# A change to a kernel

A Trainium2 kernel in Tile. Each change is traced through the code before it is run; then its result is given, and at the end why.

## The inputs

From the reference program:

~~~python
D_MODEL = 1024
BATCH = 1
SEQ = 1024
DEPTH = 1
N_META = 16
BLOCK_Q = 128
SB_HEADS = 8
SB_HEAD_DIM = 64
SB_WIDTH = SB_HEADS * SB_HEAD_DIM
DSA_HEADS = 8
DSA_HEAD_DIM = 64
DSA_WIDTH = DSA_HEADS * DSA_HEAD_DIM
IDX_HEADS = 8
IDX_DIM = 64
TOPK_MAX = 256
REL_BUCKETS = 32
REL_MAX_DIST = 128
LN_EPS = 1e-5
DEEPNORM_ALPHA = (2.0 * DEPTH) ** 0.25
DEEPNORM_BETA = (8.0 * DEPTH) ** -0.25
COLS = [SB_WIDTH, SB_WIDTH, SB_WIDTH, SB_WIDTH,
        DSA_WIDTH, DSA_HEAD_DIM, DSA_HEAD_DIM, DSA_WIDTH,
        IDX_HEADS * IDX_DIM, IDX_DIM, IDX_HEADS,
        D_MODEL, D_MODEL]
IN_COLS = sum(COLS)
kernel_name = "hybrid_stickbreak_dsa_gated"
_drawn_inputs = setup_inputs
def setup_inputs(seed: int = 0) -> dict:
    key = jax.random.key(seed)
    ks = jax.random.split(key, 16)
    f32 = jnp.float32
    n = lambda k, shape, s: (jax.random.normal(k, shape, f32) * s).astype(f32)
    return {
        "x": n(ks[0], (BATCH, SEQ, D_MODEL), 1.0),
        "meta_tokens": n(ks[1], (N_META, D_MODEL), 1.0),
        "ln_in_g": 1.0 + n(ks[2], (D_MODEL,), 0.02),
        "ln_in_b": n(ks[3], (D_MODEL,), 0.02),
        "rel_bias": n(ks[4], (REL_BUCKETS, DSA_HEADS), 0.5),
        "w_in": n(ks[5], (DEPTH, D_MODEL, IN_COLS), D_MODEL ** -0.5),
        "b_gate": n(ks[6], (DEPTH, 2 * D_MODEL), 0.02),
        "idx_kn_g": 1.0 + n(ks[7], (DEPTH, IDX_DIM), 0.02),
        "idx_kn_b": n(ks[8], (DEPTH, IDX_DIM), 0.02),
        "w_pa": n(ks[9], (DEPTH, SB_WIDTH, D_MODEL), SB_WIDTH ** -0.5 * DEEPNORM_BETA),
        "w_pb": n(ks[10], (DEPTH, DSA_WIDTH, D_MODEL), DSA_WIDTH ** -0.5 * DEEPNORM_BETA),
        "w_o": n(ks[11], (DEPTH, D_MODEL, D_MODEL), D_MODEL ** -0.5 * DEEPNORM_BETA),
        "ln_g": 1.0 + n(ks[12], (DEPTH, D_MODEL), 0.02),
        "ln_b": n(ks[13], (DEPTH, D_MODEL), 0.02),
    }
def setup_inputs(seed=0):
    import zlib
    import numpy as np
    out = dict(_drawn_inputs(seed))
    spreads = {}
    factors = {'meta_tokens': 8.0,
     'ln_in_g': 2.77,
     'ln_in_b': 2.962,
     'rel_bias': 8.0,
     'b_gate': 8.0,
     'idx_kn_g': 8.0,
     'idx_kn_b': 8.0,
     'w_pb': 4.227,
     'ln_g': 2.892,
     'ln_b': 2.747}
    for name, (base, spread) in spreads.items():
        noise = np.random.default_rng([zlib.crc32(name.encode()), seed]).standard_normal(out[name].shape)
        drawn = base * np.exp(spread * noise) if base else spread * noise
        out[name] = __import__('jax').numpy.asarray(drawn.astype(out[name].dtype))
    for name, factor in factors.items():
        out[name] = (out[name] * factor).astype(out[name].dtype)
    return out
~~~

## The kernel

This version passes the check below.

~~~python
from contextlib import ExitStack
import concourse.bass as bass
import concourse.tile as tile
from concourse import mybir
from concourse._compat import with_exitstack
from concourse.masks import make_identity
F32 = mybir.dt.float32
F32R = mybir.dt.float32r
BF16 = mybir.dt.bfloat16
I32 = mybir.dt.int32
I16 = mybir.dt.int16
U16 = mybir.dt.uint16
AF = mybir.ActivationFunctionType
ALU = mybir.AluOpType
AX = mybir.AxisListType
PSUM = bass.MemoryType.PSUM
DRAM = bass.MemoryType.DRAM
D = 1024
KT = 8
NM = 16
S = 1024
T = S + NM
NB = 8
TOPK = 256
EPS = 1e-5
ALPHA = 2.0 ** 0.25
WI_SCALE = 8 ** -0.5 * 64 ** -0.5
FILL = -3.4028234663852886e38
BIG = 1e30
NBW = 400
NF = 127 + NBW
MM = 1.0 / 2400
TR = 0.107
HT0 = 0.5
Q_A, K_A, V_A, Z_A, Q_B, KV_B, Z_B, QI, KI, GA, GB = 0, 4, 8, 12, 16, 20, 21, 25, 29, 30, 38
N_WT = 46
def w_in_starts():
    st = [128 * i for i in range(25)]
    st += [3200 + 128 * i for i in range(4)]
    st += [3712]
    st += [3784 + 128 * i for i in range(16)]
    return st
def weave(*parts):
    live = [[g, max(total, 1e-6), a, b, 0.0] for g, total, a, b in parts]
    while live:
        p = min(live, key=lambda q: q[2] + (q[3] - q[2]) * q[4] / q[1])
        c = next(p[0], None)
        if c is None:
            live.remove(p)
        else:
            p[4] += c
class Feed:
    def __init__(self, gen):
        self.gen, self.owed = gen, 0.0
    def take(self, amount):
        self.owed += amount
        while self.owed > 1e-9:
            c = next(self.gen, None)
            if c is None:
                return
            self.owed -= c
            yield c
    def rest(self):
        yield from self.gen
def run(gen):
    for _ in gen:
        pass
def key_chunks(j):
    lk = T - 128 * j
    k0 = 128 * j
    parts = {1040: [256, 512, 272], 912: [400, 512], 784: [272, 512], 656: [256, 400],
             528: [256, 272], 400: [400], 272: [272], 144: [144]}[lk]
    out = []
    for n in parts:
        if n < 256:
            out.append((k0 - (256 - n), 256, 256 - n))
        else:
            out.append((k0, n, 0))
        k0 += n
    return out
def off(j):
    return sum(T - 128 * i for i in range(j))
@with_exitstack
def layer_kernel(ctx: ExitStack, tc: tile.TileContext, x, meta, g_col, b_col, g_row, b_row, rel,
                 w_in, bgate, kn_g, kn_b, w_pa, w_pb, w_o, ln_g, ln_b, onehot, out):
    nc = tc.nc
    cst = ctx.enter_context(tc.tile_pool(name="cst", bufs=1))
    sb = ctx.enter_context(tc.tile_pool(name="sb", bufs=1))
    ps = ctx.enter_context(tc.tile_pool(name="ps", bufs=1, space=PSUM))
    dr = ctx.enter_context(tc.tile_pool(name="dr", bufs=1, space=DRAM))
    A, G, SY = nc.scalar, nc.gpsimd, nc.sync
    BUFS = dict(hT=8, wr=2, wh=4, wl=4, sm=4, sm2=8)
    pools = {}
    def open_pool(name, side="left", **bufs):
        pool = tc.tile_pool(name=name, bufs=1, reuse_waits="tile", side=side)
        p = pool.__enter__()
        for t, n in bufs.items():
            BUFS[t] = n
            pools[t] = p
        return pool, p
    def sbt(shape, dt, tag, name):
        return pools.get(tag, sb).tile(shape, dt, name=name, tag=tag, bufs=BUFS[tag])
    PSB = dict(pj=2, z=2, tr=2, pv=2)
    wk_pool, _ = open_pool("wk", sq=6, A=2, at=2, atl=2, yt=1, gs=1)
    def after(ins, name):
        if name is not None:
            tc.add_manual_dep(ins.ins, name,
                              mybir.DependencyInfo(mybir.DependencyClass.NoSync, mybir.DependencyReason.DATA),
                              reason="program order")
    last_pe = [None]
    def pin(ins):
        after(ins, last_pe[0])
        last_pe[0] = ins.ins.name
    class Vector:
        mode, last = "free", None
        def __getattr__(self, op):
            def call(*args, **kw):
                ins = getattr(nc.vector, op)(*args, **kw)
                if self.mode != "free":
                    after(ins, self.last)
                if self.mode != "behind":
                    self.last = ins.ins.name
                return ins
            return call
    V = Vector()
    def mm(*args, **kw):
        pin(nc.tensor.matmul(*args, **kw))
    def tp(*args):
        pin(nc.tensor.transpose(*args))
    def pst(tag, name):
        return ps.tile([128, 512], F32, name=name, tag=tag, bufs=PSB[tag])
    def f(ap):
        return ap.bitcast(F32)
    ident = cst.tile([128, 128], F32, name="ident")
    make_identity(nc, ident)
    ident_h = cst.tile([128, 128], BF16, name="ident_h")
    V.tensor_copy(ident_h, ident)
    not_before = cst.tile([128, 128], BF16, name="not_before")
    V.memset(not_before, -30000.0)
    G.affine_select(not_before, not_before, [[-1, 128]], ALU.is_ge, 0.0, base=0, channel_multiplier=1)
    gc = cst.tile([128, KT], F32, name="gc")
    bc = cst.tile([128, KT], F32, name="bc")
    bg = cst.tile([128, 16], F32, name="bg")
    kg = cst.tile([128, 1], F32, name="kg")
    kb_ = cst.tile([128, 1], F32, name="kb_")
    tailm = cst.tile([128, 1], F32, name="tailm")
    st_all = cst.tile([128, NB + 1, 2], F32, name="st_all")
    def rstd_of(var, dst, tmp):
        V.tensor_scalar(tmp, var, EPS, None, op0=ALU.add)
        A.activation(dst, tmp, AF.Sqrt)
        V.reciprocal(dst, dst)
        y2 = sbt(list(dst.shape), F32, "sm2", "y2")
        V.tensor_tensor(y2, dst, dst, ALU.mult)
        V.tensor_tensor(y2, y2, tmp, ALU.mult)
        V.tensor_scalar(y2, y2, -0.5, 1.5, op0=ALU.mult, op1=ALU.add)
        V.tensor_tensor(dst, dst, y2, ALU.mult)
    def moments(src, n, mv):
        s6 = sbt([128, 2, 6], F32, "sm", "s6")
        for hh in range(2):
            V.bn_stats(s6[:n, hh, :], src[:, 512 * hh:512 * hh + 512])
        V.bn_aggr(mv[:n], s6[:n])
    hT = [sbt([128, 2, T], F32R, "hT", f"hT{k}") for k in range(KT)]
    def load_w(src):
        out_ = []
        for i in range(2):
            raw = sbt([128, 512], F32, "wr", "wraw")
            SY.dma_start(raw, src[:, 512 * i:512 * i + 512])
            hi = sbt([128, 512], F32R, "wh", "whi")
            lo = sbt([128, 512], F32R, "wl", "wlo")
            A.activation(hi, raw, AF.Copy)
            G.tensor_tensor(lo, raw, f(hi), ALU.subtract)
            out_.append((hi, lo))
        return out_
    Q_CH = [(0, 0, 512), (1, 512, 512)]
    K_CH = [(0, 0, 348), (1, 348, 346), (2, 694, 346)]
    def projections(items):
        W, posts = {}, []
        for it in items[:2]:
            if it[0] not in W:
                W[it[0]] = load_w(w_in[it[0]])
            yield 0.0
        for i, (wt, chunks, evac, post) in enumerate(items):
            left = [it[0] for it in items[i:]]
            if wt not in W:
                W[wt] = load_w(w_in[wt])
            if len({n_ for n_ in left if n_ in W}) < 2:
                for n_ in left:
                    if n_ not in W:
                        W[n_] = load_w(w_in[n_])
                        break
            for ci, c0, n in chunks:
                p = pst("pj", "pj")
                for k in range(KT):
                    hi, lo = W[wt][k // 4]
                    wk = slice(128 * (k % 4), 128 * (k % 4) + 128)
                    mm(p[:, :n], hi[:, wk], hT[k][:, 0, c0:c0 + n], start=(k == 0), stop=False)
                    mm(p[:, :n], hi[:, wk], hT[k][:, 1, c0:c0 + n], start=False, stop=False)
                    mm(p[:, :n], lo[:, wk], hT[k][:, 0, c0:c0 + n], start=False, stop=(k == KT - 1))
                    yield 3 * n * MM
                    if k == 3 and posts:
                        yield from posts.pop(0)()
                evac(ci, c0, n, p)
            if post:
                posts.append(post)
        while posts:
            yield from posts.pop(0)()
    SQ, SK, VS, SIL = {}, {}, {}, {}
    def q_item(wt, scale, key, chunks=Q_CH):
        def evac(ci, c0, n, p):
            a = sbt([128, 2, 512], F32R, "A", "aq")
            A.activation(a[:, 0], p, AF.Copy, scale=scale)
            V.scalar_tensor_tensor(a[:, 1], p, scale, f(a[:, 0]), op0=ALU.mult, op1=ALU.subtract)
            SQ[key, ci] = []
            for h in range(2):
                t = sbt([128, 2, 512], F32R, "sq", "sq")
                for o in (0, 64):
                    SY.dma_start(f(t[o:o + 64]), f(a[64 * h:64 * h + 64]))
                SQ[key, ci].append(t)
        return wt, chunks, evac, None
    def k_item(wt, key, rows, extra=None, post=None):
        def evac(ci, c0, n, p):
            if ci == 0:
                SK[key] = [sbt([128, T], F32R, "sk", "sk") for _ in rows]
            cs = slice(c0, c0 + n)
            for t, r in zip(SK[key], rows):
                A.activation(t[0:64, cs], p[r:r + 64, :n], AF.Copy)
                V.tensor_tensor(t[64:128, cs], p[r:r + 64, :n], f(t[0:64, cs]), ALU.subtract)
            if extra:
                extra(ci, c0, n, p)
        return wt, K_CH, evac, post
    def v_tiles(vt, rows, dsts, flips):
        ph, pl = [0 if not fl else 64 for fl in flips], [64 if not fl else 0 for fl in flips]
        for t0, nt in ((0, 4), (4, 4)):
            p = pst("tr", "vtr")
            for i in range(nt):
                tp(p[:, 128 * i:128 * i + 128], vt[:, 128 * (t0 + i):128 * (t0 + i) + 128], ident)
            p3 = p.rearrange("p (t d) -> p t d", t=4)
            for r, dst, a, b in zip(rows, dsts, ph, pl):
                A.activation(dst[:, t0:t0 + nt, a:a + 64], p3[:, :, r:r + 64], AF.Copy)
                V.tensor_tensor(dst[:, t0:t0 + nt, b:b + 64], p3[:, :, r:r + 64],
                                f(dst[:, t0:t0 + nt, a:a + 64]), ALU.subtract)
            yield 4 * TR
        p = pst("tr", "vtr")
        tp(p[:, 0:128], vt[:, T - 128:T], ident)
        for r, dst, a, b in zip(rows, dsts, ph, pl):
            A.activation(dst[:, 8, a:a + 64], p[:, r:r + 64], AF.Copy, scale=tailm)
            V.scalar_tensor_tensor(dst[:, 8, b:b + 64], p[:, r:r + 64], tailm, f(dst[:, 8, a:a + 64]),
                                   op0=ALU.mult, op1=ALU.subtract)
        yield TR
    def v_item(m):
        vt = []
        def evac(ci, c0, n, p):
            if ci == 0:
                vt.append(sbt([128, T], F32, "A", "kv"))
            A.activation(vt[0][:, c0:c0 + n], p[:, :n], AF.Copy)
        def post():
            VS[m] = [sbt([128, 9, 128], F32R, "vs", "vs") for _ in range(2)]
            yield from v_tiles(vt[0], (0, 64), VS[m], (False, True))
        return V_A + m, K_CH, evac, post
    def z_item(m):
        def evac(ci, c0, n, p):
            t = sbt([128, 512], F32, "sil", "sil")
            A.activation(t, p, AF.Sigmoid)
            V.tensor_tensor(t, p, t, ALU.mult)
            SIL[m, ci] = t
        return Z_A + m, Q_CH, evac, None
    g_d = dr.tile([16, 128, S], F32, name="g_d")
    n_gates = [0]
    def gate_item():
        n_ = n_gates[0]
        n_gates[0] += 1
        def evac(ci, c0, n, p):
            t = sbt([128, 512], F32, "gs", "gs")
            A.activation(t, p, AF.Identity, bias=bg[:, n_:n_ + 1])
            SY.dma_start(g_d[n_][:, c0:c0 + n], t)
        return GA + n_, Q_CH, evac, None
    def qk(j, c0, n, q2, sk, mask=None):
        p = pst("z", "z")
        qs = slice(128 * (j % 4), 128 * (j % 4) + 128)
        mm(p[:, :n], q2[:, 0, qs], sk[:, c0:c0 + n], start=True, stop=False)
        if mask is not None:
            mm(p[:, mask:mask + 128], ident_h, not_before, start=False, stop=False)
        mm(p[:, :n], q2[:, 1, qs], sk[:, c0:c0 + n], start=False, stop=True)
        return p
    def qk_cost(j):
        return sum(2 * n * MM for _, n, _ in key_chunks(j))
    VST = []
    vtb = []
    def kv_evac(ci, c0, n, p):
        if ci == 0:
            vtb.append(sbt([128, T], F32, "A", "vtb"))
            V.memset(vtb[0][0:64], 0.0)
        A.activation(vtb[0][64:128, c0:c0 + n], p[64:128, :n], AF.Copy)
    def kv_post():
        VST.append(sbt([128, 9, 128], F32R, "vs", "vst"))
        yield from v_tiles(vtb[0], (64,), (VST[0],), (False,))
    ki = {}
    wsc = cst.tile([128, NB, 8], F32, name="wsc")
    m9 = cst.tile([128, 9], F32, name="m9")
    v9 = cst.tile([128, 9], F32, name="v9")
    t9 = cst.tile([128, 9], F32, name="t9")
    def ki_evac(ci, c0, n, p):
        if ci == 0:
            ki["t"] = sbt([128, T], F32, "A", "kv")
        A.activation(ki["t"][:, c0:c0 + n], p[:, :n], AF.Copy)
    def ki_norm():
        kt, kn = ki["t"], kip.tile([128, 9, 72], F32, name="kn")
        V.memset(kn[:, 8, :], 0.0)
        for t0, nt in ((0, 4), (4, 4)):
            p = pst("tr", "ktr")
            for i in range(nt):
                tp(p[:, 128 * i:128 * i + 128], kt[:, 128 * (t0 + i):128 * (t0 + i) + 128], ident)
            A.activation(kn[:, t0:t0 + nt, :], p.rearrange("p (t d) -> p t d", t=4)[:, :, 0:72], AF.Copy)
        p = pst("tr", "ktr")
        tp(p[:NM, 0:128], kt[:, S:T], ident)
        A.activation(kn[:NM, 8, :], p[:NM, 0:72], AF.Copy)
        yield 9 * TR
        V.tensor_scalar(wsc, kn[:, 0:NB, 64:72], WI_SCALE, None, op0=ALU.mult)
        kx = kip.tile([128, 9, 64], F32, name="kx")
        kq = kip.tile([128, 9, 64], F32, name="kq")
        V.tensor_reduce(m9, kn[:, :, 0:64], AX.X, ALU.add)
        V.tensor_scalar(m9, m9, 1.0 / 64, None, op0=ALU.mult)
        V.tensor_tensor(kx, kn[:, :, 0:64], m9[:, :, None].to_broadcast([128, 9, 64]), ALU.subtract)
        V.tensor_tensor(kq, kx, kx, ALU.mult)
        V.tensor_reduce(v9, kq, AX.X, ALU.add)
        V.tensor_scalar(v9, v9, 1.0 / 64, None, op0=ALU.mult)
        rstd_of(v9, v9, t9)
        ki["k2"] = kip.tile([128, 9, 2, 64], F32, name="k2")
        for i in range(2):
            V.tensor_tensor(ki["k2"][:, :, i, :], kx, v9[:, :, None].to_broadcast([128, 9, 64]), ALU.mult)
    def ki_stack():
        k2 = ki["k2"]
        kf = kip.tile([128, T], F32, name="kf")
        for t0, nt in ((0, 4), (4, 4), (8, 1)):
            p = pst("tr", "ktr")
            for i in range(nt):
                w = NM if t0 + i == 8 else 128
                tp(p[:, 128 * i:128 * i + w], k2[:w, t0 + i].rearrange("p a d -> p (a d)"), ident[:w, :w])
            w = NM if t0 == 8 else 512
            A.activation(kf[:, 128 * t0:128 * t0 + w], p[:, :w], AF.Identity, scale=kg, bias=kb_)
        kh = kip.tile([128, T], F32R, name="kh")
        V.tensor_copy(kh, kf)
        V.tensor_copy(ski[0:64], kf[0:64])
        V.tensor_tensor(ski[64:128], kf[64:128], f(kh[64:128]), ALU.subtract)
        yield 9 * TR
    Q0, Q1 = [Q_CH[0]], [Q_CH[1]]
    todo = [q_item(QI, 1.0, "i0", Q0), (KI, K_CH, ki_evac, ki_norm), q_item(QI, 1.0, "i0", Q1),
            q_item(QI + 1, 1.0, "i1", Q0)]
    g0 = gate_item()
    todo += [(g0[0], Q0, g0[2], ki_stack), (g0[0], Q1, g0[2], None)]
    todo += [q_item(QI + 1, 1.0, "i1", Q1), q_item(QI + 2, 1.0, "i2"), q_item(QI + 3, 1.0, "i3")]
    def qkv(m):
        return [q_item(Q_A + m, 0.125, f"a{m}"), k_item(K_A + m, m, (0, 64)), v_item(m)]
    todo += qkv(0)
    for m in range(4):
        todo += [gate_item(), z_item(m)]
        if m < 3:
            todo += qkv(m + 1)
        else:
            todo += [q_item(Q_B, 0.125, "b0"), k_item(KV_B, "b", (0,), kv_evac, kv_post)]
        todo += [gate_item() for _ in range(2 if m < 3 else 1)]
    for m in range(1, 4):
        todo += [q_item(Q_B + m, 0.125, f"b{m}"), gate_item()]
    todo += [gate_item()]
    assert n_gates[0] == 16
    pj = Feed(projections(todo))
    ln_pool, lnp = open_pool("ln", c=9, hf=4)
    xs = [sbt([128, D], F32, "c", "xt") for _ in range(NB)]
    mt = sbt([NM, D], F32, "c", "mt")
    mst = lnp.tile([128, 1, 2], F32, name="mst")
    def load_x(u, parts=1):
        for c0 in range(0, D, D // parts):
            SY.dma_start(xs[u][:, c0:c0 + D // parts], x[128 * u:128 * u + 128, c0:c0 + D // parts])
    def rstds(st):
        t1 = sbt([128, st.shape[1]], F32, "sm2", "t1")
        rstd_of(st[:, :, 1], st[:, :, 1], t1)
    def norm(u):
        mean, rstd = st_all[:, u, 0:1], st_all[:, u, 1:2]
        if u % 2:
            nb = sbt([128, 1], F32, "sm2", "nb")
            V.scalar_tensor_tensor(nb, mean, -1.0, rstd, op0=ALU.mult, op1=ALU.mult)
            A.activation(xs[u], xs[u], AF.Identity, scale=rstd, bias=nb)
        else:
            V.tensor_scalar(xs[u], xs[u], mean, rstd, op0=ALU.subtract, op1=ALU.mult)
    def to_hT(half):
        cols = slice(512 * half, 512 * half + 512)
        for k in range(KT):
            p = pst("tr", "xtr")
            for i in range(4):
                tp(p[:, 128 * i:128 * i + 128], xs[4 * half + i][:, 128 * k:128 * k + 128], ident)
            hf = sbt([128, 512], F32, "hf", "hf")
            A.activation(hf, p, AF.Identity, scale=gc[:, k:k + 1], bias=bc[:, k:k + 1])
            V.tensor_copy(hT[k][:, 0, cols], hf)
            (G if k % 2 else V).tensor_tensor(hT[k][:, 1, cols], hf, f(hT[k][:, 0, cols]), ALU.subtract)
            yield 4 * TR
    load_x(0, 2)
    SY.dma_start(gc, g_col)
    SY.dma_start(bc, b_col)
    for u in range(1, 4):
        load_x(u)
    next(pj.gen)
    load_x(4)
    next(pj.gen)
    for u in range(5, 8):
        load_x(u)
    SY.dma_start(mt, meta)
    SY.dma_start(bg, bgate)
    SY.dma_start(kg, kn_g)
    SY.dma_start(kb_, kn_b)
    V.mode = "order"
    for u in range(3):
        moments(xs[u], 128, st_all[:, u, :])
        if u == 1:
            rstds(st_all[:, 0:2])
    moments(xs[3], 128, st_all[:, 3, :])
    norm(0)
    norm(1)
    rstds(st_all[:, 2:4])
    norm(2)
    norm(3)
    for k, _ in enumerate(to_hT(0)):
        if k % 2:
            moments(xs[4 + k // 2], 128, st_all[:, 4 + k // 2, :])
    V.memset(mst, 1.0)
    moments(mt, NM, mst[:, 0])
    rstds(st_all[:, 4:8])
    for u in range(4, 8):
        norm(u)
    rstds(mst)
    V.tensor_scalar(mt, mt, mst[:NM, 0, 0:1], mst[:NM, 0, 1:2], op0=ALU.subtract, op1=ALU.mult)
    V.memset(tailm, 1.0)
    G.affine_select(tailm, tailm, [[0, 1]], ALU.is_ge, 0.0, base=-112, channel_multiplier=1)
    relt = cst.tile([32, 8], F32, name="relt")
    oh = lnp.tile([32, NF], F32, name="oh")
    fd = dr.tile([128, 8, NF], F32, name="fd")
    rb = lnp.tile([8, NF], F32, name="rb")
    fd0 = dr.tile([8, NF], F32, name="fd0")
    def meta_hT():
        p = pst("tr", "mtr")
        for k in range(KT):
            tp(p[:, 16 * k:16 * k + 16], mt[:, 128 * k:128 * k + 128], ident[:NM, :NM])
        hm = lnp.tile([128, KT, NM], F32, name="hm")
        V.tensor_tensor(hm, p[:, 0:128].rearrange("p (k t) -> p k t", k=KT),
                        gc[:, :, None].to_broadcast([128, KT, NM]), ALU.mult)
        V.tensor_tensor(hm, hm, bc[:, :, None].to_broadcast([128, KT, NM]), ALU.add)
        for k in range(KT):
            G.tensor_copy(hT[k][:, 0, S:T], hm[:, k])
            G.tensor_tensor(hT[k][:, 1, S:T], hm[:, k], f(hT[k][:, 0, S:T]), ALU.subtract)
        yield 8 * TR
    weave((pj.take(860 * 24 * MM), 860 * 24 * MM, 0, 1), (to_hT(1), 32 * TR, HT0, 1))
    run(meta_hT())
    V.mode = "free"
    SY.dma_start(relt, rel)
    SY.dma_start(oh, onehot)
    for c0, n in ((0, 512), (512, NF - 512)):
        p = pst("tr", "rbp")
        mm(p[:8, :n], relt, oh[:, c0:c0 + n], start=True, stop=True)
        A.activation(rb[:, c0:c0 + n], p[:8, :n], AF.Copy)
    SY.dma_start(fd0, rb)
    SY.dma_start(fd, fd0[None, :, :].to_broadcast([128, 8, NF]))
    ln_pool.__exit__(None, None, None)
    att_pool, attp = open_pool("att", scr=1)
    mk_all = attp.tile([128, off(NB)], BF16, name="mk_all")
    idx_pool, idxp = open_pool("idx", r=3)
    ski = idxp.tile([128, T], F32R, name="ski")
    sc = idxp.tile([128, off(NB)], F32, name="sc")
    sc_d = dr.tile([128, off(NB)], F32, name="sc_d")
    ki_pool, kip = open_pool("ki")
    run(pj.take((692 + 512 * 4) * 24 * MM + 18 * TR))
    ki_pool.__exit__(None, None, None)
    kv_pool, _ = open_pool("kv", side="right", sk=3, vs=3)
    def score_of(j):
        return sc[:, off(j):off(j) + T - 128 * j]
    first = [True] * NB
    def idx_scores(m, c):
        for h in range(2):
            for j in range(4 * c, 4 * c + 4):
                s = score_of(j)
                w = wsc[:, j, 2 * m + h:2 * m + h + 1]
                for c0, n, sk in key_chunks(j):
                    z = qk(j, c0, n, SQ[f"i{m}", c][h], ski)
                    r = sbt([128, 512], F32, "r", "r")
                    A.activation(r[:, :n - sk], z[:, sk:n], AF.Relu)
                    o = c0 + sk - 128 * j
                    d = s[:, o:o + n - sk]
                    if first[j]:
                        V.tensor_scalar(d, r[:, :n - sk], w, 0.0, op0=ALU.mult, op1=ALU.add)
                    else:
                        V.scalar_tensor_tensor(d, r[:, :n - sk], w, d, op0=ALU.mult, op1=ALU.add)
                    yield 2 * n * MM
                first[j] = False
    for m in range(4):
        for c in range(2):
            cost = sum(2 * qk_cost(j) for j in range(4 * c, 4 * c + 4))
            fill = 512 * 24 * MM if (m, c) < (3, 0) else 1040 * 12 * MM
            weave((idx_scores(m, c), cost, 0, 1), (pj.take(fill), fill, 0, 1))
    NK = NB - 1
    SM = [128, NK]
    cnt = cst.tile(SM, F32, name="cnt")
    hit = cst.tile(SM, F32, name="hit")
    sgn = cst.tile(SM, F32, name="sgn")
    ofs = cst.tile(SM, F32, name="ofs")
    lofs = cst.tile(SM, F32, name="lofs")
    need = cst.tile(SM, F32, name="need")
    cand = cst.tile(SM, F32, name="cand")
    top = cst.tile(SM, F32, name="top")
    rowm = cst.tile(SM, I32, name="rowm")
    thr = cst.tile(SM, I32, name="thr")
    thl = cst.tile(SM, I32, name="thl")
    xk = mk_all.bitcast(I16)
    yk = mk_all.bitcast(U16)
    def span(j):
        return slice(off(j), off(j) + T - 128 * j)
    def width(j):
        return T - 128 * j
    def count(src, col, j):
        scr = sbt([128, T], BF16, "scr", "scr")
        V.tensor_scalar(scr[:, :width(j)], src, col[:, j:j + 1], 0.0, op0=ALU.is_ge, op1=ALU.add,
                        accum_out=cnt[:, j:j + 1])
    zero7 = cst.tile(SM, F32, name="zero7")
    V.memset(zero7, 0.0)
    for j in range(NK):
        s = score_of(j)
        G.affine_select(s[:, 0:128], s[:, 0:128], [[1, 128]], ALU.is_ge, FILL, base=0, channel_multiplier=-1)
        SY.dma_start(sc_d[:, span(j)], s)
        count(s, zero7, j)
    V.tensor_scalar(hit, cnt, TOPK - 0.5, None, op0=ALU.is_ge)
    V.tensor_scalar(rowm, hit, -1.0, None, op0=ALU.add)
    V.tensor_scalar(ofs, hit, -1.0, None, op0=ALU.add)
    V.tensor_scalar(sgn, hit, 2.0, -1.0, op0=ALU.mult, op1=ALU.add)
    V.tensor_scalar(lofs, ofs, -65535.0, None, op0=ALU.mult)
    V.tensor_tensor(need, ofs, cnt, ALU.mult)
    V.tensor_scalar(need, need, float(TOPK), None, op0=ALU.add)
    for j in range(NK):
        h16 = score_of(j).bitcast(I16).rearrange("p (n two) -> p n two", two=2)[:, :, 1]
        V.tensor_scalar(xk[:, span(j)], h16, sgn[:, j:j + 1], ofs[:, j:j + 1], op0=ALU.mult, op1=ALU.add)
    V.memset(cand, float(1 << 14))
    idx_pool.__exit__(None, None, None)
    def step(keys, b):
        for j in range(NK):
            count(keys[:, span(j)], cand, j)
            yield 1
        V.tensor_tensor(hit, cnt, need, ALU.is_ge)
        V.scalar_tensor_tensor(cand, hit, float(1 << b), cand, op0=ALU.mult, op1=ALU.add)
        V.tensor_scalar(cand, cand, -(2.0 ** (b - 1) if b else 1.0), None, op0=ALU.add)
    def low_halves():
        V.tensor_copy(top, cand)
        V.tensor_scalar(cand, cand, 1.0, None, op0=ALU.add)
        for j in range(NK):
            count(xk[:, span(j)], cand, j)
            yield 1
        V.tensor_tensor(need, need, cnt, ALU.subtract)
        for j in range(NK):
            st = sbt([128, T], F32, "se", "st")
            SY.dma_start(st[:, :width(j)], sc_d[:, span(j)])
            lw = sbt([128, T], U16, "scr", "lw")
            l16 = st.bitcast(U16).rearrange("p (n two) -> p n two", two=2)[:, :width(j), 0]
            V.tensor_scalar(lw[:, :width(j)], l16, sgn[:, j:j + 1], lofs[:, j:j + 1], op0=ALU.mult, op1=ALU.add)
            V.scalar_tensor_tensor(yk[:, span(j)], xk[:, span(j)], top[:, j:j + 1], lw[:, :width(j)],
                                   op0=ALU.is_equal, op1=ALU.mult)
            yield 1
        V.memset(cand, float(1 << 15))
    def causal_mask(s):
        G.affine_select(s[:, 0:128], s[:, 0:128], [[1, 128]], ALU.is_ge, -BIG, base=0, channel_multiplier=-1)
    def select(j):
        w = width(j)
        s = sbt([128, T], F32, "se", "s")
        SY.dma_start(s[:, :w], sc_d[:, span(j)])
        t_ = f(thr)
        count(s[:, :w], t_, j)
        V.tensor_scalar(cnt[:, j:j + 1], cnt[:, j:j + 1], -float(TOPK), None, op0=ALU.add)
        yield 1
        e = sbt([128, T], I16, "scr", "e")
        V.tensor_scalar(e[:, :w], s[:, :w], t_[:, j:j + 1], None, op0=ALU.is_equal)
        V.tensor_tensor_scan(e[:, :w], e[:, :w], e[:, :w], 0.0, ALU.add, ALU.max)
        yield 1
        V.tensor_scalar(e[:, :w], e[:, :w], cnt[:, j:j + 1], None, op0=ALU.is_gt)
        V.scalar_tensor_tensor(e[:, :w], s[:, :w], t_[:, j:j + 1], e[:, :w], op0=ALU.is_equal, op1=ALU.mult)
        V.scalar_tensor_tensor(e[:, :w], s[:, :w], t_[:, j:j + 1], e[:, :w], op0=ALU.is_gt, op1=ALU.add)
        G.tensor_scalar(mk_all[:, span(j)], e[:, :w], -1.0, BIG, op0=ALU.add, op1=ALU.mult)
        if j == NK - 1:
            causal_mask(mk_all[:, span(j)])
        yield 1
    def topk():
        for b in range(14, -1, -1):
            yield from step(xk, b)
        yield from low_halves()
        for b in range(15, -1, -1):
            yield from step(yk, b)
        V.tensor_copy(thr, top)
        V.tensor_copy(thl, cand)
        V.scalar_tensor_tensor(thr, thr, 16, thl, op0=ALU.logical_shift_left, op1=ALU.bitwise_or)
        V.tensor_tensor(thr, thr, rowm, ALU.bitwise_xor)
        s = mk_all[:, span(NB - 1)]
        V.memset(s, 0.0)
        causal_mask(s)
        for j in range(NK - 1, -1, -1):
            yield from select(j)
    TOPK_OPS = 33 * NK + 2 * NK
    def behind(gen):
        while True:
            V.mode = "behind"
            c = next(gen, None)
            V.mode = "free"
            if c is None:
                return
            yield c
    tk = Feed(behind(topk()))
    stk_pool, stkp = open_pool("stk", ba=1, bb=1, sil=2, ys=2, se=1, c0=1, c1=1, c2=1, c3=1)
    ya_d = dr.tile([4, 128, S], F32, name="ya_d")
    at0 = stkp.tile([128, 3, 128], F32R, name="at0")
    V.tensor_scalar(at0[:, 2], ident, 0.0, None, op0=ALU.mult)
    CT = {}
    def stick_scores(m, h, pr):
        w0 = T - 256 * pr
        ct = CT[m, h, pr] = sbt([128, 2 * w0 - 128], F32, f"c{pr}", "ct")
        for bi in range(2):
            j, cb, w = 2 * pr + bi, bi * w0, w0 - 128 * bi
            bt = sbt([128, T - 128 * bi], F32, "bb" if bi else "ba", "bt")
            for ci, (c0, n, s) in enumerate(key_chunks(j)):
                z = qk(j, c0, n, SQ[f"a{m}", pr // 2][h], SK[m][h], s if ci == 0 else None)
                o = c0 + s - 128 * j
                A.activation(bt[:, o:o + n - s], z[:, s:n], AF.Sigmoid, scale=-1.0)
                A.activation(ct[:, cb + o:cb + o + n - s], z[:, s:n], AF.Sigmoid)
                yield 2 * n * MM
            V.tensor_tensor_scan(bt[:, :w], bt[:, :w], bt[:, :w], 1.0, ALU.mult, ALU.min)
            G.tensor_tensor(ct[:, cb + 1:cb + w], ct[:, cb + 1:cb + w], bt[:, :w - 1], ALU.mult)
    def evac_at(p, n):
        hi = sbt([128, 512], F32R, "at", "athi")
        lo = sbt([128, 512], F32R, "atl", "atlo")
        A.activation(hi[:, :n], p[:, :n], AF.Copy)
        V.tensor_tensor(lo[:, :n], p[:, :n], f(hi[:, :n]), ALU.subtract)
        return hi, lo
    YS = {}
    def stick_values(m, h, pr):
        j0, w0, c = 2 * pr, T - 256 * pr, pr // 2
        ct, v = CT.pop((m, h, pr)), VS[m][h]
        slots = list(range(j0 + 1, 9))
        pv = pst("pv", "pv")
        def turn(s0):
            p = pst("tr", "atr")
            for i in range(2):
                kt_ = slots[s0 + i]
                ka = T - 128 if kt_ == 8 else 128 * kt_
                for bi in range(2):
                    o = bi * w0 + ka - 128 * (j0 + bi)
                    tp(p[:, 256 * i + 128 * bi:256 * i + 128 * bi + 128], ct[:, o:o + 128], ident)
            return evac_at(p, 512)
        p = pst("tr", "atr")
        tp(p[:, 0:128], ct[:, 0:128], ident)
        A.activation(at0[:, 0], p[:, 0:128], AF.Copy)
        V.tensor_tensor(at0[:, 1], p[:, 0:128], f(at0[:, 0]), ALU.subtract)
        yield TR
        nxt = turn(0)
        yield 4 * TR
        for i in range(2):
            az = bass.AP(tensor=at0.tensor, offset=at0.offset + 128 * i,
                         ap=[[384, 128], [128 * (2 - i), 2], [1, 128]])
            mm(pv[:, 0:256], v[:, j0, :], az, start=(i == 0), stop=False)
        yield 2 * TR
        for s0 in range(0, len(slots), 2):
            hi_, lo_ = nxt
            if s0 + 2 < len(slots):
                nxt = turn(s0 + 2)
                yield 4 * TR
            for i in range(2):
                kt_ = slots[s0 + i]
                mm(pv[:, 0:256], v[:, kt_, :], hi_[:, 256 * i:256 * i + 256], start=False, stop=False)
                mm(pv[:, 0:256], v[:, kt_, :], lo_[:, 256 * i:256 * i + 256], start=False,
                   stop=(s0 + i == len(slots) - 1))
            yield 4 * TR
        if (m, c) not in YS:
            YS[m, c] = sbt([128, 512], F32, "ys", "ys")
        yc = YS[m, c][:, 256 * (pr % 2):256 * (pr % 2) + 256]
        a, b = 64 * h, 64 - 64 * h
        t = sbt([128, 256], F32, "yt", "yt")
        A.activation(t[a:a + 64], pv[b:b + 64, 0:256], AF.Copy)
        V.tensor_tensor(yc[a:a + 64], pv[a:a + 64, 0:256], t[a:a + 64], ALU.add)
        if h == 1:
            G.tensor_tensor(yc, yc, SIL[m, c][:, 256 * (pr % 2):256 * (pr % 2) + 256], ALU.mult)
            SY.dma_start(ya_d[m][:, 256 * pr:256 * pr + 256], yc)
    def stick_cost(pr):
        return sum(qk_cost(2 * pr + i) for i in range(2)), TR * (4 + 8 * (8 - 2 * pr))
    units = [(m, h, pr) for m in range(4) for h in range(2) for pr in range(4)]
    run(pj.take(1040 * 36 * MM))
    fill = 1040 * 24 * MM + 9 * TR
    weave((stick_scores(*units[0]), stick_cost(0)[0], 0, 0.6), (pj.take(fill), fill, 0, 1))
    def stick_busy(i):
        a, b = units[i][2], units[(i + 1) % len(units)][2]
        return 0.6 * (4 - a) + 0.5 + 2.08 * (T - 256 * b - 64) / 1000 + 2.0
    spare = [max(0.5, 12.0 - stick_busy(i)) for i in range(len(units) - 1)] + [0.0]
    for i, u in enumerate(units):
        rows = 1024 * 4 + 2080 + 1024 if u[0] < 3 else 1024 * 4 + 1040
        total = (rows * 24 * MM + 9 * TR) + 2 * sum(sum(stick_cost(pr)) for pr in range(4))
        vc = stick_cost(u[2])[1]
        parts = [(stick_values(*u), vc, 0, 0.9)]
        sc_ = 0
        if i + 1 < len(units):
            sc_ = stick_cost(units[i + 1][2])[0]
            parts.insert(0, (stick_scores(*units[i + 1]), sc_, 0, 0.6))
        fill = max(0.0, total / 8 - vc - sc_)
        n_tk = (TOPK_OPS + 1) * spare[i] / sum(spare)
        weave(*parts, (pj.take(fill), fill, 0, 1), (tk.take(n_tk), n_tk, 0, 1))
    run(tk.rest())
    stk_pool.__exit__(None, None, None)
    dsa_pool, dsap = open_pool("dsa", c=4, nbt=2, mb=4, mx=6, yb=1)
    yb_d = dr.tile([4, 128, S], F32, name="yb_d")
    LT, NBT, YB = {}, {}, {}
    def dsa_scores(m, j):
        if j == NB - 1:
            NBT[m] = sbt([128, 2, NBW], F32, "nbt", "nbt")
            SY.dma_start(NBT[m], bass.AP(tensor=fd.tensor, offset=fd.offset + 2 * m * NF + 127,
                                         ap=[[8 * NF - 1, 128], [NF, 2], [1, NBW]]))
        w = width(j)
        mk = mk_all[:, span(j)]
        sm = sbt([128, 2], F32, "sm2", "sm")
        mxs = sbt([128, 2, 3], F32, "mx", "mxs")
        chunks = key_chunks(j)
        L = []
        for h in range(2):
            lt = sbt([128, T], F32, "c", "lt")
            for ci, (c0, n, s) in enumerate(chunks):
                z = qk(j, c0, n, SQ[f"b{m}", j // 4][h], SK["b"][0])
                o = c0 + s - 128 * j
                cost, n = 2 * n * MM, n - s
                if ci == 0:
                    mb = sbt([128, NBW], F32, "mb", "mb")
                    G.tensor_tensor(mb[:, :n], mk[:, :n], NBT[m][:, h, :n], ALU.add)
                    add, init = mb[:, :n], 3e38
                else:
                    add, init = mk[:, o:o + n], mxs[:, h, ci - 1:ci]
                V.tensor_tensor_reduce(lt[:, o:o + n], z[:, s:s + n], add, -1.0, init, ALU.add, ALU.min,
                                       mxs[:, h, ci:ci + 1])
                yield cost
            A.activation(lt[:, :w], lt[:, :w], AF.Exp, scale=-1.0, bias=mxs[:, h, len(chunks) - 1:len(chunks)],
                         accum_out=sm[:, h:h + 1])
            L.append(lt)
        V.reciprocal(sm, sm)
        LT[m, j] = L, sm
    def dsa_values(m, j):
        L, sm = LT.pop((m, j))
        slots = list(range(j, 9))
        pairs = [slots[i:i + 2] for i in range(0, len(slots), 2)]
        pv = pst("pv", "pv")
        def turn(sl):
            p = pst("tr", "ptr")
            for i, kt_ in enumerate(sl):
                o = (T - 128 if kt_ == 8 else 128 * kt_) - 128 * j
                for h in range(2):
                    tp(p[:, 256 * i + 128 * h:256 * i + 128 * h + 128], L[h][:, o:o + 128], ident)
            return evac_at(p, 256 * len(sl))
        nxt = turn(pairs[0])
        yield 2 * TR * len(pairs[0])
        for i_, sl in enumerate(pairs):
            hi_, lo_ = nxt
            if i_ + 1 < len(pairs):
                nxt = turn(pairs[i_ + 1])
                yield 2 * TR * len(pairs[i_ + 1])
            for i, kt_ in enumerate(sl):
                mm(pv[:, 0:256], VST[0][:, kt_, :], hi_[:, 256 * i:256 * i + 256], start=(kt_ == j), stop=False)
                mm(pv[:, 0:256], VST[0][:, kt_, :], lo_[:, 256 * i:256 * i + 256], start=False, stop=(kt_ == 8))
            yield 2 * TR * len(sl)
        for h in range(2):
            mm(pv[64 * h:64 * h + 64, 256:384], sm[:, h:h + 1].to_broadcast([128, 64]), ident, start=True, stop=True)
        yield 4 * TR
        if m not in YB:
            YB[m] = sbt([128, S], F32, "yb", "ybt")
        t = sbt([128, 256], F32, "yt", "yt")
        A.activation(t[0:64, 0:128], pv[64:128, 0:128], AF.Copy)
        A.activation(t[64:128, 0:128], pv[0:64, 128:256], AF.Copy)
        V.tensor_tensor(t[0:64, 0:128], pv[0:64, 0:128], t[0:64, 0:128], ALU.add)
        V.tensor_tensor(t[64:128, 0:128], pv[64:128, 128:256], t[64:128, 0:128], ALU.add)
        V.tensor_tensor(YB[m][:, 128 * j:128 * j + 128], pv[:, 256:384], t[:, 0:128], ALU.mult)
        if j == 0:
            SY.dma_start(yb_d[m], YB[m])
    def dsa_cost(j):
        return 2 * qk_cost(j), TR * (4 * (9 - j) + 4)
    units = [(m, j) for m in range(4) for j in range(NB - 1, -1, -1)]
    AHEAD = 1
    for u in units[:AHEAD]:
        weave((dsa_scores(*u), 1, 0, 1))
    for i, u in enumerate(units):
        rows = 2048 if u[0] < 3 else 1024
        total = rows * 24 * MM + sum(sum(dsa_cost(j)) for j in range(NB))
        vc = dsa_cost(u[1])[1]
        parts = [(dsa_values(*u), vc, 0, 0.9)]
        sc_ = 0
        if i + AHEAD < len(units):
            sc_ = dsa_cost(units[i + AHEAD][1])[0]
            parts.insert(0, (dsa_scores(*units[i + AHEAD]), sc_, 0, 0.6))
        fill = max(0.0, total / 8 - vc - sc_)
        weave(*parts, (pj.take(fill), fill, 0, 1))
    run(pj.rest())
    dsa_pool.__exit__(None, None, None)
    att_pool.__exit__(None, None, None)
    kv_pool.__exit__(None, None, None)
    wk_pool.__exit__(None, None, None)
    tl_pool, _ = open_pool("tl", gt=6, wo=4)
    zb_pool, _ = open_pool("zb", side="right", yb_=4)
    ya_pool, _ = open_pool("yap", ya_=4, yr=4)
    yah, ybh = [], []
    for m in range(4):
        t = sbt([128, 2, S], F32R, "ya_", "ya")
        for c in range(2):
            cs = slice(512 * c, 512 * c + 512)
            yr = sbt([128, 512], F32, "yr", "yr")
            SY.dma_start(yr, ya_d[m][:, cs])
            A.activation(t[:, 0, cs], yr, AF.Copy)
            V.tensor_tensor(t[:, 1, cs], yr, f(t[:, 0, cs]), ALU.subtract)
        yah.append(t)
    def zb_item(m):
        def evac(ci, c0, n, p):
            if ci == 0:
                ybh.append(sbt([128, 2, S], F32R, "yb_", "ybh"))
            t, cs = ybh[m], slice(c0, c0 + n)
            gt = sbt([128, 512], F32, "gt", "gt")
            yr = sbt([128, 512], F32, "yr", "yr")
            SY.dma_start(yr, yb_d[m][:, cs])
            A.activation(gt, p, AF.Sigmoid)
            V.tensor_tensor(gt, p, gt, ALU.mult)
            V.tensor_tensor(gt, gt, yr, ALU.mult)
            A.activation(t[:, 0, cs], gt, AF.Copy)
            V.tensor_tensor(t[:, 1, cs], gt, f(t[:, 0, cs]), ALU.subtract)
        return Z_B + m, Q_CH, evac, None
    run(projections([zb_item(m) for m in range(4)]))
    def branch(w, i, yh, c, tag):
        p = pst(tag, "br")
        cs = slice(512 * c, 512 * c + 512)
        hi, lo = w[i]
        for k in range(4):
            wk = slice(128 * k, 128 * k + 128)
            mm(p, hi[:, wk], yh[k][:, 0, cs], start=(k == 0), stop=False)
            mm(p, hi[:, wk], yh[k][:, 1, cs], start=False, stop=False)
            mm(p, lo[:, wk], yh[k][:, 0, cs], start=False, stop=(k == 3))
        return p
    def load_gate(n_, c):
        t = sbt([128, 512], F32, "gt", "gt")
        SY.dma_start(t, g_d[n_][:, 512 * c:512 * c + 512])
        A.activation(t, t, AF.Sigmoid)
        return t
    def load_wo(k, tag):
        t = sbt([128, 2, S], F32R, tag, "wo")
        for h_ in range(2):
            ws = slice(512 * h_, 512 * h_ + 512)
            raw = sbt([128, 512], F32, "wr", "wraw")
            SY.dma_start(raw, w_o[k][:, ws])
            A.activation(t[:, 0, ws], raw, AF.Copy)
            V.tensor_tensor(t[:, 1, ws], raw, f(t[:, 0, ws]), ALU.subtract)
        return t
    M, wo = [], []
    w = load_w(w_pa[0]), load_w(w_pb[0])
    steps = [(n_, c) for n_ in range(8) for c in range(2)]
    AH = 1
    gates = [(load_gate(n_, c), load_gate(8 + n_, c)) for n_, c in steps[:AH]]
    for i, (n_, c) in enumerate(steps):
        if c == 0:
            M.append(sbt([128, 2, S], F32R, "hT", "M"))
        if (n_ % 2, c) == (0, 0):
            wa, wb = w
        if i + AH < len(steps):
            gates.append([load_gate(8 * b + steps[i + AH][0], steps[i + AH][1]) for b in range(2)])
        (ga, gb), cs = gates[i], slice(512 * c, 512 * c + 512)
        p = branch(wa, n_ % 2, yah, c, "z")
        V.tensor_tensor(ga, p, ga, ALU.mult)
        p = branch(wb, n_ % 2, ybh, c, "tr")
        V.tensor_tensor(gb, p, gb, ALU.mult)
        G.tensor_tensor(ga, ga, gb, ALU.add)
        A.activation(M[n_][:, 0, cs], ga, AF.Copy)
        V.tensor_tensor(M[n_][:, 1, cs], ga, f(M[n_][:, 0, cs]), ALU.subtract)
        if (n_ % 2, c) == (1, 0) and n_ < 7:
            w = load_w(w_pa[n_ // 2 + 1]), load_w(w_pb[n_ // 2 + 1])
        if n_ >= 4 and c == 0:
            wo.append(load_wo(n_ - 4, "wo"))
    ya_pool.__exit__(None, None, None)
    wo_pool, _ = open_pool("wo2", wo_=4)
    for k in range(4, 8):
        wo.append(load_wo(k, "wo_"))
    zb_pool.__exit__(None, None, None)
    def row_bc(src, tag, name):
        t = sbt([128, D], F32, tag, name)
        SY.dma_start(t, bass.AP(tensor=src.tensor, offset=src.offset, ap=[[0, 128], [1, D]]))
        return t
    end_pool, _ = open_pool("end", side="right", rows=4, xr=4)
    agr = row_bc(g_row, "rows", "agr")
    abr = row_bc(b_row, "rows", "abr")
    lgr = row_bc(ln_g, "rows", "lgr")
    lbr = row_bc(ln_b, "rows", "lbr")
    xrs = []
    for u in range(NB):
        xr = sbt([128, D], F32, "xr", "xr")
        SY.dma_start(xr, x[128 * u:128 * u + 128, :])
        V.tensor_scalar(xr, xr, st_all[:, u, 0:1], st_all[:, u, 1:2], op0=ALU.subtract, op1=ALU.mult)
        G.tensor_tensor(xr, xr, agr, ALU.mult)
        G.tensor_tensor(xr, xr, abr, ALU.add)
        xrs.append(xr)
    def out_part(u, c0, n, p, ks):
        us = slice(128 * u, 128 * u + 128)
        cs = slice(c0, c0 + n)
        for k in ks:
            mm(p[:, :n], M[k][:, 0, us], wo[k][:, 0, cs], start=(k == 0), stop=False)
            mm(p[:, :n], M[k][:, 0, us], wo[k][:, 1, cs], start=False, stop=False)
            mm(p[:, :n], M[k][:, 1, us], wo[k][:, 0, cs], start=False, stop=(k == KT - 1))
    for u in range(NB):
        xr, us = xrs[u], slice(128 * u, 128 * u + 128)
        cuts = [(0, 512), (512, 512)] if u < NB - 1 else [(0, 512), (512, 256), (768, 256)]
        s6 = sbt([128, 3, 6], F32, "sm", "s6")
        for ci, (c0, n) in enumerate(cuts):
            cs = slice(c0, c0 + n)
            if u == 0 and ci == 0:
                early = {(v, d): pst("pj" if v else "pv", "po") for v in range(2) for d in (0, 512)}
                for (v, d), q in early.items():
                    out_part(v, d, 512, q, range(4))
            if u < 2:
                p = early[u, c0]
                out_part(u, c0, n, p, range(4, KT))
            else:
                p = pst(("pj", "pv", "z", "tr")[(2 * u + ci) % 4], "po")
                out_part(u, c0, n, p, range(KT))
            V.scalar_tensor_tensor(xr[:, cs], xr[:, cs], ALPHA, p[:, :n], op0=ALU.mult, op1=ALU.add)
            V.bn_stats(s6[:, ci, :], xr[:, cs])
        mv = sbt([128, 2], F32, "sm2", "mv")
        V.bn_aggr(mv, s6[:, 0:len(cuts)])
        t1 = sbt([128, 1], F32, "sm2", "t1")
        rs = sbt([128, 1], F32, "sm2", "rs")
        rstd_of(mv[:, 1:2], rs, t1)
        for c in range(2):
            cs = slice(512 * c, 512 * c + 512)
            V.scalar_tensor_tensor(xr[:, cs], xr[:, cs], mv[:, 0:1], lgr[:, cs], op0=ALU.subtract, op1=ALU.mult)
        for c in range(2):
            cs = slice(512 * c, 512 * c + 512)
            V.scalar_tensor_tensor(xr[:, cs], xr[:, cs], rs, lbr[:, cs], op0=ALU.mult, op1=ALU.add)
            SY.dma_start(out[us, cs], xr[:, cs])
    end_pool.__exit__(None, None, None)
    wo_pool.__exit__(None, None, None)
    tl_pool.__exit__(None, None, None)
def _arrays(inputs):
    import numpy as np
    a = {k: np.asarray(v) for k, v in inputs.items()}
    w = a["w_in"][0]
    wt = np.stack([w[:, s:s + 128].reshape(KT, 128, 128).transpose(1, 0, 2).reshape(128, 1024)
                   for s in w_in_starts()])
    def br(v):
        v = v[0].reshape(4, 128, 4, 2, 128)
        return v.transpose(2, 1, 3, 0, 4).reshape(4, 128, 1024)
    max_exact, nbk, md = 16, 32, 128
    dist = np.arange(NF) - 127
    d0 = np.maximum(dist, 0)
    nf = np.maximum(d0, 1).astype(np.float32)
    large = max_exact + (np.log(nf / max_exact) / np.log(md / max_exact) * (nbk - max_exact)).astype(np.int32)
    large = np.minimum(large, nbk - 1)
    bucket = np.where(d0 < max_exact, d0, large)
    oh = np.zeros((32, NF), np.float32)
    oh[bucket, np.arange(NF)] += 1
    oh[31, :] -= 1
    return {
        "x": a["x"][0][::-1], "meta": a["meta_tokens"][::-1],
        "g_col": a["ln_in_g"].reshape(KT, 128).T, "b_col": a["ln_in_b"].reshape(KT, 128).T,
        "g_row": a["ln_in_g"].reshape(1, D), "b_row": a["ln_in_b"].reshape(1, D),
        "rel": a["rel_bias"], "w_in": wt, "bgate": a["b_gate"][0].reshape(16, 128).T,
        "kn_g": np.tile(a["idx_kn_g"][0], 2).reshape(128, 1), "kn_b": np.tile(a["idx_kn_b"][0], 2).reshape(128, 1),
        "w_pa": br(a["w_pa"]), "w_pb": br(a["w_pb"]), "w_o": a["w_o"][0].reshape(KT, 128, D),
        "ln_g": a["ln_g"], "ln_b": a["ln_b"], "onehot": oh,
    }
def kernel(**inputs):
    import numpy as np
    import concourse.bacc as bacc
    from concourse.bass_utils import run_bass_kernel_spmd
    nc = bacc.Bacc("TRN2", target_bir_lowering=False, num_devices=1)
    arrays, args = {}, []
    for name, v in _arrays(inputs).items():
        v = np.ascontiguousarray(v)
        arrays[f"in_{name}_dram"] = v
        args.append(nc.dram_tensor(f"in_{name}_dram", v.shape, mybir.dt.from_np(v.dtype), kind="ExternalInput").ap())
    args.append(nc.dram_tensor("out_0_dram", (S, D), F32, kind="ExternalOutput").ap())
    with tile.TileContext(nc, schedule_with_timeline_sim=True) as tc:
        layer_kernel(tc, *args)
    r = run_bass_kernel_spmd(nc, [arrays], core_ids=[0])
    return np.ascontiguousarray(r.results[0]["out_0_dram"][::-1])[None]
~~~

## The check

Each version is built for the chip and then run in the instruction-level simulator with its race detector on. The run must end, and the outputs must be finite and agree with the reference within bounds. A version can fail by a data race, a semaphore race, a deadlock, NaN or inf, wrong values, a read of memory that it has not written, or a refusal by the build. The simulator fills memory that was never written with NaN and refuses most reads of bytes that still belong to an earlier tile. Tile gives a tile its slot at its first write; tiles of one tag take their slots in the order in which the code first writes them, while other ready work may be reordered; a deadlock over slots is found when the kernel is built.

## Change 1, to the kernel above

~~~diff
--- before.py
+++ after.py
@@ -32,6 +32,7 @@
 MM = 1.0 / 2400
 TR = 0.107
 HT0 = 0.5
+TK_END = 22
 Q_A, K_A, V_A, Z_A, Q_B, KV_B, Z_B, QI, KI, GA, GB = 0, 4, 8, 12, 16, 20, 21, 25, 29, 30, 38
 N_WT = 46
 def w_in_starts():
@@ -100,7 +101,7 @@
         return pool, p
     def sbt(shape, dt, tag, name):
         return pools.get(tag, sb).tile(shape, dt, name=name, tag=tag, bufs=BUFS[tag])
-    PSB = dict(pj=2, z=2, tr=2, pv=2)
+    PSB = dict(pj=2, z=2, tr=3, pv=1)
     wk_pool, _ = open_pool("wk", sq=6, A=2, at=2, atl=2, yt=1, gs=1)
     def after(ins, name):
         if name is not None:
@@ -596,7 +597,7 @@
         causal_mask(s)
         for j in range(NK - 1, -1, -1):
             yield from select(j)
-    TOPK_OPS = 33 * NK + 2 * NK
+    TOPK_OPS = 33 * NK + 3 * NK
     def behind(gen):
         while True:
             V.mode = "behind"
@@ -688,7 +689,7 @@
     def stick_busy(i):
         a, b = units[i][2], units[(i + 1) % len(units)][2]
         return 0.6 * (4 - a) + 0.5 + 2.08 * (T - 256 * b - 64) / 1000 + 2.0
-    spare = [max(0.5, 12.0 - stick_busy(i)) for i in range(len(units) - 1)] + [0.0]
+    spare = [max(0.5, 12.0 - stick_busy(i)) for i in range(TK_END)] + [0.0] * (len(units) - TK_END)
     for i, u in enumerate(units):
         rows = 1024 * 4 + 2080 + 1024 if u[0] < 3 else 1024 * 4 + 1040
         total = (rows * 24 * MM + 9 * TR) + 2 * sum(sum(stick_cost(pr)) for pr in range(4))
~~~

### Trace

1. The diff, hunk by hunk.
   - `TK_END = 22`: a new module constant, a Python integer that touches no memory.
   - `PSB = dict(pj=2, z=2, tr=3, pv=1)`: PSUM tag `tr` goes from 2 to 3 slots and tag `pv` from 2 to 1.
   - `TOPK_OPS = 33 * NK + 3 * NK`: the budget for weaving the top-k goes from 245 to 252.
   - `spare`: positive weights for units 0 to 21 only, then zeros.

2. PSUM space. Each `pst` tile is `[128, 512]` fp32, which is 2048 bytes per partition, one bank. The slots sum to 2+2+3+1 = 8 banks, as 2+2+2+2 did. The Trainium skill gives 8 banks of 2 KiB per partition, so the space fits exactly.

3. `spare` and `TK_END`. In the stick phase `units` has 4·2·4 = 32 entries. The new list has 22 + 10 = 32, so `spare[i]` is in range for i = 31. At i = 0 the weight is max(0.5, 12 − stick_busy(0)), where the pairs are 0 and 1: 2.4 + 0.5 + 2.08·0.72 + 2.0 ≈ 6.4, leaving about 5.6. For i ≥ 22, `n_tk` is 0 and `take(0)` adds nothing to `owed`; `weave` guards the division with `max(total, 1e-6)`. Nothing divides by zero.

4. `TOPK_OPS`. The yields of `topk()` are 15·7 = 105, then 7 + 7 in `low_halves`, 16·7 = 112, and 3·7 = 21 in `select`: 252 in all. The new constant equals that count. With the +1 in `n_tk`, the top-k ends around unit 21, and `run(tk.rest())` takes any remainder. Does finishing early read anything unwritten? The order inside the generator is unchanged, `mk_all` is first read by `dsa_scores` afterwards, and `se` and `scr` are used in the same sequence. `behind` restores `V.mode = "free"` when the generator ends. This place closes.

5. Tag `tr` with three slots. Its tiles come from `turn`, `v_tiles`, `branch` and others, each written, evacuated and dropped. Another slot only loosens the wait, so no cycle is added there.

6. Tag `pv` with one slot in the stick phase. Does unit i+1 wait on something behind itself? `stick_values` writes `pv[:, 0:256]` over its slots, then reads it with `A.activation(t[a:a + 64], pv[b:b + 64, 0:256], AF.Copy)` and `V.tensor_tensor(yc[a:a + 64], ...)`. Those reads need unit i's matmuls and `yt`/`ys` slots. Unit i+1's first `mm(pv[:, 0:256], ...)` is traced after them. All its predecessors on TensorE lie earlier, so the unit waits and proceeds.

7. Tag `pv` in the DSA phase. `dsa_values` also holds one `pv` tile per unit: `pv[:, 0:256]`, then `pv[64 * h:64 * h + 64, 256:384]`, then five readers ending in `V.tensor_tensor(YB[m]..., pv[:, 256:384], ...)`. The next unit's tile starts after these in the trace. One slot is enough here too.

8. Tag `pv` in the output phase. `early = {(v, d): pst("pj" if v else "pv", "po") for v in range(2) for d in (0, 512)}` makes (0,0) and (0,512) under `pv`, and (1,0) and (1,512) under `pj`. How many `pv` tiles are live together? The loop `for (v, d), q in early.items(): out_part(v, d, 512, q, range(4))` runs k = 0..3, 12 matmuls per tile, in the order (0,0), (0,512), (1,0), (1,512). Only then comes `out_part(u, c0, n, p, range(4, KT))` for (0,0), followed by its reader `V.scalar_tensor_tensor(xr[:, cs], xr[:, cs], ALPHA, p[:, :n], ...)`. So (0,0) and (0,512) overlap in lifetime and need two slots; `pj` still has two.

9. Following the slot: (0,0) takes the only `pv` slot at its first matmul. The first matmul of (0,512), k = 0, needs that slot free. The release of (0,0) depends on all its accessors, including matmuls k = 4..7 and the vector read.

10. Could TensorE take k = 4..7 of (0,0) first? Every `mm` calls `pin`, which adds `after(ins, last_pe[0])`, so each matmul must follow the one traced before it. Matmul k = 4 of (0,0) is therefore behind the (0,512) block. The (0,512) block waits for the release, the release waits for k = 7 of (0,0), and k = 7 waits for the (0,512) block: a closed cycle.

11. Forecast by weight: the cycle of steps 8 to 10 holds on every schedule, and a slot deadlock is found while the kernel is built, before any value is computed. The other hunks close. The version should fail with a deadlock over the `pv` slot.

Verdict before the run: it deadlocks (chance of passing: 2 in 100).

### Result

The version deadlocked.

~~~text
DeadlockException: Deadlock detected!
Tile po_11038 (needed by I-11053, InstMatmult from kernel.py::128) is waiting for a slot of tag 'pv' of pool 'ps' (bufs=1); all of that tag's slots are held by po_11037.
Tile xr_11016 (needed by I-11017, InstDMACopy from kernel.py::892) is waiting for a slot of tag 'xr' (without tag= or offset=, a tile's tag is its name) of pool 'end' (bufs=4); all of that tag's slots are held by xr_10996, xr_11001, xr_11006, xr_11011.
If the tiles on a line above must be live at the same time, raise bufs= for their tag or give some of them another tag.
  line 976, in kernel: with tile.TileContext(nc, schedule_with_timeline_sim=True) as tc:
~~~

## Trying a fix

Steps 8 to 10 found this. The `po_11037` holding `pv` (bufs=1) is tile (0,0), and the waiting `po_11038` is (0,512). The `xr_11016` line follows, since row tiles release only after their output work. Both early tiles need slots together, and `tr` has three.

~~~diff
--- before.py
+++ after.py
@@ -909,5 +909,5 @@
             cs = slice(c0, c0 + n)
             if u == 0 and ci == 0:
-                early = {(v, d): pst("pj" if v else "pv", "po") for v in range(2) for d in (0, 512)}
+                early = {(v, d): pst("pj" if v else "tr", "po") for v in range(2) for d in (0, 512)}
                 for (v, d), q in early.items():
                     out_part(v, d, 512, q, range(4))
~~~

Tiles (0,0) and (0,512) now hold two of three `tr` slots, and the `v` = 1 tiles hold both `pj` slots, so no early matmul waits for a later one. The last `branch` tile is read by work traced earlier. PSUM stays at eight banks. From `u` = 2 on, each tile is read before its tag recurs. The remaining risk is a slot fault elsewhere that this one hid; `pv` otherwise has one live tile at a time. Chance of passing: 94 in 100.

The patched version passed the check.

The run confirms that moving (0,0) and (0,512) to `tr` cures the build deadlock and ends the `xr` wait too, with no manual dependency added; nothing was run on a chip. The change is kept whole: `tr=3`, `pv=1`, `TK_END` and the 252 budget passed together, and none of them was tested alone. While the early tiles live, `tr` has one slot left, and consecutive `pv` tiles cannot overlap. The code shows no other place to mend.

## Why change 1 failed

A slot is free only after all accessors of its tile have finished. `pin` keeps TensorE in traced order, so a tile begun before an earlier tile of its tag is finished needs a slot of its own. Before the change, `pv=2` gave (0,0) and (0,512) one each, and finished outputs freed the `xr` slots.

On a chip. The build stops while the instructions are being ordered, so no program exists and nothing reaches a chip.

The trace in hindsight. The forecast was right. Step 8 decided it by finding two `pv` tiles live together, and steps 9 and 10 closed the cycle through `pin`. The recount holds: 8 banks, 32 entries in `spare`, 252 yields, 12 matmuls per early tile, five readers in the DSA phase. One clause of step 4 is false: `mk_all` is not first read by `dsa_scores`, since `count` reads its bytes earlier through `xk` and `yk`, and `causal_mask` reads it in place; those reads follow their writes in the code, so the step's conclusion stands. The trace did not foresee the `xr` line, and that wait went away with the cycle. The failing build left the top-k budget untested; the patched version keeps `TK_END = 22` and the 252 budget, and passes.

To carry over. When a change lowers the slot count of a tag, look through every phase for tiles of that tag that are begun together and finished later. Check whether a fixed order, such as the pinned TensorE order here, puts a later tile's first write before the last use of the earlier tile whose slot it needs.
